# A change to a kernel

A Trainium2 kernel in raw Bass for eight cores. Each change is traced through the code before it is run; then its result is given, and at the end why.

## The inputs

From the reference program:

~~~python
D_MODEL = 1024
BATCH = 8
SEQ = 2048
DEPTH = 2
MIX_WIDTH = D_MODEL // 2
RET_HEADS = 4
RET_V_DIM = MIX_WIDTH // RET_HEADS
RET_QK_DIM = RET_V_DIM // 2
RET_CHUNK = 128
SC_WIDTH = MIX_WIDTH
SC_KERNEL = 3
CF_WIDTH = MIX_WIDTH
CF_KERNEL = 31
N_BRANCH = 3
D_FF = int(round(8 * D_MODEL / 3 / 256)) * 256
FFN_KERNEL = 3
ROPE_BASE = 10000.0
EPS = 1e-6
IN_SIZES = [RET_HEADS * RET_QK_DIM, RET_HEADS * RET_QK_DIM, MIX_WIDTH, MIX_WIDTH,
            SC_WIDTH, SC_WIDTH, SC_WIDTH, CF_WIDTH, CF_WIDTH, N_BRANCH * D_MODEL]
IN_WIDTH = sum(IN_SIZES)
def setup_inputs(seed: int = 0) -> dict:
    key = jax.random.key(seed)
    ks = jax.random.split(key, 20)
    f32 = jnp.float32
    def w(k, shape, fan_in):
        return jax.random.normal(k, shape, f32) * (fan_in ** -0.5)
    def gain(k, shape):
        return 1.0 + 0.02 * jax.random.normal(k, shape, f32)
    def small(k, shape):
        return 0.01 * jax.random.normal(k, shape, f32)
    L = DEPTH
    return {
        "x": jax.random.normal(ks[0], (BATCH, SEQ, D_MODEL), f32),
        "norm_mix_pre": gain(ks[1], (L, D_MODEL)),
        "norm_mix_post": gain(ks[2], (L, D_MODEL)),
        "norm_ffn_pre": gain(ks[3], (L, D_MODEL)),
        "norm_ffn_post": gain(ks[4], (L, D_MODEL)),
        "w_in": w(ks[5], (L, D_MODEL, IN_WIDTH), D_MODEL),
        "w_ret_out": w(ks[6], (L, MIX_WIDTH, D_MODEL), MIX_WIDTH),
        "sc_conv_w": w(ks[7], (L, SC_KERNEL, SC_WIDTH), SC_KERNEL),
        "w_sc_out": w(ks[8], (L, SC_WIDTH, D_MODEL), SC_WIDTH),
        "cf_conv_w": w(ks[9], (L, CF_KERNEL, CF_WIDTH), CF_KERNEL),
        "cf_conv_b": small(ks[10], (L, CF_WIDTH)),
        "cf_ln_g": gain(ks[11], (L, CF_WIDTH)),
        "cf_ln_b": small(ks[12], (L, CF_WIDTH)),
        "w_cf_out": w(ks[13], (L, CF_WIDTH, D_MODEL), CF_WIDTH),
        "w_o": w(ks[14], (L, D_MODEL, D_MODEL), D_MODEL),
        "w_up": w(ks[15], (L, D_MODEL, 2 * D_FF), D_MODEL),
        "ffn_conv_w": w(ks[16], (L, FFN_KERNEL, 2 * D_FF), FFN_KERNEL),
        "w_down": w(ks[17], (L, D_FF, D_MODEL), D_FF),
    }
~~~

## The kernel

This version passes the check below. Parts that the changes do not touch are left out, as marked.

~~~python
import numpy as np
import concourse.bass as bass
import concourse.mybir as mybir
from concourse.bass_utils import run_bass_kernel_spmd
F32 = mybir.dt.float32
BF16 = mybir.dt.bfloat16
AF = mybir.ActivationFunctionType
ALU = mybir.AluOpType
D = 1024
SEQ = 2048
NL = 2
NFF = 22
EPS = 1e-6
# ... lines 14 to 17 left out
C_ID, C_DM, C_XI, C_ZS, C_GC, C_DL = 0, 128, 640, 896, 1152, 1154
# ... lines 19 to 32 left out
    for name, kc, n in blocks:
# ... lines 34 to 70 left out
    for name, kc, n in blocks:
# ... lines 72 to 88 left out
    fw = np.asarray(inp["ffn_conv_w"][l], np.float32)
    pv[:, PV_FGW:PV_FGW + 66] = fw[:, :2816].reshape(3, NFF, 128).transpose(2, 1, 0).reshape(128, 66)
    pv[:, PV_FVW:PV_FVW + 66] = fw[:, 2816:].reshape(3, NFF, 128).transpose(2, 1, 0).reshape(128, 66)
    return pv
# ... lines 93 to 99 stand in the diff
    for h in range(4):
        dm = np.where(c >= m, gam[h] ** np.maximum(c - m, 0), 0.0) * 0.125
        sl_ = [0, 2, 1, 3][h]
        cst[:, C_DM + sl_ * 128:C_DM + (sl_ + 1) * 128] = dm
        cst[:, C_ZS + h * 64:C_ZS + (h + 1) * 64] = (0.125 * gam[h] ** (127 - np.arange(128)))[:, None]
    p = np.arange(128)
    for ch in range(2):
        hh = ch * 2 + p // 64
        xi = gam[hh][:, None] ** (np.arange(128)[None, :] + 1.0)
        cst[:, C_XI + ch * 128:C_XI + (ch + 1) * 128] = xi
        cst[:, C_GC + ch] = gam[hh] ** 128
# ... lines 111 to 114 left out
    rope = np.stack([np.cos(ang), sign * np.sin(ang)], axis=0)
    return cst.astype(np.float32), rope.astype(np.float32)
class Sem:
# ... lines 118 to 122 left out
    def inc(self, key, by=1):
        self.n += by
        self.at[key] = self.n
        return by
    def note(self, key):
        self.at[key] = self.n
# ... lines 129 to 131 left out
    def wait_ge(self, *a):
        return self
    def then_inc(self, *a):
        return self
# ... lines 136 to 139 left out
class Eng:
# ... lines 141 to 143 left out
    def wait_ge(self, sem, key):
        v = sem.count(key)
        if self.past.get(sem.name, 0) < v:
            self.past[sem.name] = v
            self.e.wait_ge(sem.h, v)
class Banks:
# ... lines 150 to 155 left out
        self.freed = [self.first] * 8
    def take(self, key, sem, freed_key, n=1):
        if n == 2:
            self.g += self.g % 2
        b = self.g % 8
        self.g += n
        free = self.freed[b:b + n]
        self.freed[b:b + n] = [(sem, freed_key)] * n
        self.at[key] = b
        return b, (free[0] if n == 1 else free)
def build():
# ... lines 167 to 172 left out
    cst_d = nc.dram_tensor("cst", [128, NCST], F32, kind="ExternalInput").ap()
    rope_d = nc.dram_tensor("rope", [2, 128, SEQ], F32, kind="ExternalInput").ap()
    out_d = nc.dram_tensor("out", [SEQ, D], F32, kind="ExternalOutput").ap()
    X = nc.alloc_sbuf_tensor("X", [128, 8, D], F32)
    HT = nc.alloc_sbuf_tensor("HT", [128, 8, 1024], BF16)
# ... lines 178 to 187 left out
    GH = nc.alloc_sbuf_tensor("GH", [128, NL, 4, 30], BF16)
# ... lines 189 to 192 left out
    NRM = nc.alloc_sbuf_tensor("NRM", [128, 4, 8], F32)
    HALF = nc.alloc_sbuf_tensor("HALF", [128, 4], F32)
    PS = nc.alloc_psum_tensor("PS", [128, 8, 512], F32)
    ARENA = nc.alloc_sbuf_tensor("arena", [128, 105 * 512], BF16)
    def place(kb, shape, dtype):
        n = int(np.prod(shape))
        o = int(kb * 512)
        a = ARENA[:, o:o + n * (2 if dtype == F32 else 1)]
        if dtype == F32:
            a = a.bitcast(F32)
        if len(shape) == 1:
            return a
        if len(shape) == 2:
            return a.rearrange("p (a b) -> p a b", a=shape[0])
        return a.rearrange("p (a b c) -> p a b c", a=shape[0], b=shape[1])
    ART, AST, ACFT = place(0, [4, 1024], BF16), place(8, [4, 1024], BF16), place(16, [4, 1024], BF16)
    QT, KT, QXT = place(24, [2, 1024], BF16), place(28, [2, 1024], BF16), place(32, [2, 1024], BF16)
    ROPE = [place(66, [2, 512], F32), place(36, [2, 512], F32)]
    T1, T2 = [place(40 + 2 * i, [512], F32) for i in range(2)], [place(44 + 2 * i, [512], F32) for i in range(2)]
    CX, SB = [place(48 + 2 * i, [512], F32) for i in range(2)], [place(48 + 2 * i, [512], F32) for i in range(2)]
    VB, SG = [place(52 + i, [512], BF16) for i in range(2)], [place(54 + i, [512], BF16) for i in range(2)]
    KZ, SMK = [place(56 + i, [256], BF16) for i in range(2)], [place(58 + i, [512], BF16) for i in range(2)]
    ON, AA = [place(60 + 2 * i, [512], F32) for i in range(2)], [place(64 + i, [512], BF16) for i in range(2)]
# ... lines 216 to 222 stand in the diff
    SGM = [place(40 + 2 * i, [512], F32) for i in range(3)]
    MM_, TM = [place(46 + 2 * i, [512], F32) for i in range(2)], [place(50 + 2 * i, [512], F32) for i in range(2)]
    WD, ACTT = place(0, [NFF, 1024], BF16), place(44, [NFF, 1024], BF16)
    ACC = [[place(88 + 8 * i + 4 * gv, [1024], F32) for gv in range(2)] for i in range(2)]
    PN = {"f": [place(76 + 4 * i, [1024], F32) for i in range(2)], "m": [place(88 + 4 * i, [1024], F32) for i in range(2)]}
    HN = {"f": [place(84 + 2 * i, [1024], BF16) for i in range(2)], "m": [place(96 + 2 * i, [1024], BF16) for i in range(2)]}
    SQ = {"f": [place(72 + 2 * i, [1024], BF16) for i in range(2)], "m": [place(100 + 2 * i, [1024], BF16) for i in range(2)]}
# ... lines 230 to 234 left out
    block_no = {b: i for i, b in enumerate(stream)}
# ... lines 236 to 244 left out
    def ring(s, name):
        lo, hi = lies[block_no[(s, name)]]
        return RING[:, lo // 2:hi // 2].rearrange("p (k n) -> p k n", n=offs[name][2])
    def before(s, i):
        return (s, i - 1) if i > 0 else (s - 2, 7)
    with nc.cleanup_on_exit():
# ... lines 251 to 257 left out
        pre_mm, qk_mm, ret_mm, sc_mm = Sem(nc, "pre_mm"), Sem(nc, "qk_mm"), Sem(nc, "ret_mm"), Sem(nc, "sc_mm")
        cf_mm, ln_mm, mrg_mm, y_mm, up_mm = Sem(nc, "cf_mm"), Sem(nc, "ln_mm"), Sem(nc, "mrg_mm"), Sem(nc, "y_mm"), Sem(nc, "up_mm")
        pre_act, ret_act, sc_act, cf_act = Sem(nc, "pre_act"), Sem(nc, "ret_act"), Sem(nc, "sc_act"), Sem(nc, "cf_act")
        ln_pool, ln_act, mrg_act, post_act, up_act = Sem(nc, "ln_pool"), Sem(nc, "ln_act"), Sem(nc, "mrg_act"), Sem(nc, "post_act"), Sem(nc, "up_act")
        cst_dve = Sem(nc, "cst_dve")
        pre_dve, qk_dve, ret_dve, sc_dve = Sem(nc, "pre_dve"), Sem(nc, "qk_dve"), Sem(nc, "ret_dve"), Sem(nc, "sc_dve")
        cf_dve, ln_dve, mrg_dve, post_dve = Sem(nc, "cf_dve"), Sem(nc, "ln_dve"), Sem(nc, "mrg_dve"), Sem(nc, "post_dve")
        up_dve = Sem(nc, "up_dve")
        pre_pool, post_pool, ret_pool, up_pool = Sem(nc, "pre_pool"), Sem(nc, "post_pool"), Sem(nc, "ret_pool"), Sem(nc, "up_pool")
# ... lines 267 to 271 left out
        banks = Banks((cst_in, "none"))
        def bank(key):
            return PS[:, banks.at[key], :]
# ... lines 275 to 282 left out
        def tensor_prog(pe):
            def block_ready(s, name):
                i = block_no[(s, name)]
                pe.wait_ge(ring_in[i % 8], i)
            def ht_ready(s, sub, t):
                pe.wait_ge(pre_act, (s, sub, t, "ht"))
            def transposes(s, sub, t, spare=None):
                k = (s, sub, t)
                if spare is None:
                    b, free = banks.take(("tr",) + k, pre_act, k + ("ht",))
                    pe.wait_ge(*free)
# ... lines 294 to 303 left out
            def qk(s):
                for pt in range(2):
                    for which in ("q", "k"):
                        W = ring(s, which)
                        block_ready(s, which)
                        ht_ready(s, "m", pt * 4 + 3)
                        for c in range(2):
                            for half in range(2):
                                key = (s, which, pt, c, half)
                                b, free = banks.take(("qk",) + key, qk_dve, key)
                                pe.wait_ge(*free)
# ... lines 315 to 322 left out
            def ret_front(s, i):
                l, hf = s % 2, s // 2
                n = hf * 8 + i
                tok = slice(i * 128, (i + 1) * 128)
# ... lines 327 to 330 left out
                b, free = banks.take(("v",) + k, ret_act, k + ("v",))
                pe.wait_ge(*free)
                for kc in range(8):
                    t = pe.e.matmul(PS[:, b, :], lhsT=HT[:, kc, tok], rhs=Wv[:, kc, :], start=kc == 0, stop=kc == 7)
                t.then_inc(ret_mm.h, ret_mm.inc(k + ("v",)))
                block_ready(s, "g")
                b, free = banks.take(("g",) + k, ret_act, k + ("g",))
                pe.wait_ge(*free)
                for kc in range(8):
                    t = pe.e.matmul(PS[:, b, :], lhsT=HT[:, kc, tok], rhs=Wg[:, kc, :], start=kc == 0, stop=kc == 7)
                t.then_inc(ret_mm.h, ret_mm.inc(k + ("g",)))
                b, free = banks.take(("kt",) + k, ret_dve, k + ("kz",))
                pe.wait_ge(*free)
                pe.wait_ge(qk_dve, (s, "rope", "k", i // 4, 1))
                for c in range(2):
                    t = pe.e.transpose(out=bank_b(("kt",) + k)[:, c * 128:(c + 1) * 128], in_=KT[:, c, tok], identity=IDB[:])
                t.then_inc(ret_mm.h, ret_mm.inc(k + ("kt",)))
                for ab in range(2):
                    b, free = banks.take(("s%d" % ab,) + k, ret_dve, k + ("sm%d" % ab,))
                    pe.wait_ge(*free)
                for h in range(4):
                    o = HS[h]
                    rows = slice((h % 2) * 64, (h % 2) * 64 + 64)
# ... lines 354 to 359 stand in the diff
                pe.wait_ge(ret_act, k + ("v",))
                pe.wait_ge(ret_dve, k + ("sm1",))
                if n > 0:
                    pe.wait_ge(ret_dve, before(s, i) + ("rb",))
                    pe.wait_ge(qk_dve, (s, "qx", i // 4))
                for h in range(4):
                    o = HS[h]
                    rows = slice((h % 2) * 64, (h % 2) * 64 + 64)
                    out = bank(("o%d" % (o // 2),) + k)[:, (o % 2) * 128:(o % 2) * 128 + 128]
                    t = pe.e.matmul(out, lhsT=SMK[i % 2][:, o * 128:(o + 1) * 128], rhs=VB[i % 2][:, h * 128:(h + 1) * 128],
                                    start=True, stop=n == 0)
                    if n > 0:
                        t = pe.e.matmul(out, lhsT=QXT[rows, h // 2, tok], rhs=RB[rows, l, h // 2, :], start=False, stop=True)
                t.then_inc(ret_mm.h, ret_mm.inc(k + ("o",)))
                if n < 15:
                    b, free = banks.take(("kv",) + k, ret_dve, k + ("rs",))
                    pe.wait_ge(*free)
                    pe.wait_ge(ret_dve, k + ("kz",))
                    for p in range(2):
                        t = pe.e.matmul(PS[:, b, p * 256:(p + 1) * 256], lhsT=KZ[i % 2][:, p * 128:(p + 1) * 128],
                                        rhs=VB[i % 2][:, p * 256:(p + 1) * 256], start=True, stop=True)
                    t.then_inc(ret_mm.h, ret_mm.inc(k + ("kv",)))
            def ret_tail(s, i):
                k = (s, i)
                b, free = banks.take(("at",) + k, ret_act, k + ("art",))
                pe.wait_ge(*free)
                pe.wait_ge(ret_dve, k + ("aa",))
                for k4 in range(4):
                    t = pe.e.transpose(out=bank_b(("at",) + k)[:, k4 * 128:(k4 + 1) * 128],
# ... lines 389 to 403 stand in the diff
                for pt in range(2):
                    for c in range(3):
                        key = (s, j, pt, c)
                        b, free = banks.take(("sc",) + key, sc_dve if c == 2 else sc_act, key)
                        pe.wait_ge(*free)
                        for kc in range(8):
                            t = pe.e.matmul(PS[:, b, :], lhsT=W[:, kc, c * 128:(c + 1) * 128],
                                            rhs=HT[:, kc, pt * 512:(pt + 1) * 512], start=kc == 0, stop=kc == 7)
                        t.then_inc(sc_mm.h, sc_mm.inc(key))
                sc_mm.note(("block", block_no[(s, "sc%d" % j)]))
            def sc_tail(s, j):
                for pt in range(2):
                    key = (s, j, pt, "u")
                    b, free = banks.take(("sc",) + key, sc_dve, key)
                    pe.wait_ge(*free)
                    pe.wait_ge(sc_dve, (s, j, 1, 2))
                    for t3 in range(3):
                        t = pe.e.matmul(PS[:, b, :], lhsT=DGS[j % 2][:, t3, :], rhs=PJ[j % 2][:, pt * 512 + t3:pt * 512 + t3 + 512],
                                        start=t3 == 0, stop=t3 == 2)
                    t.then_inc(sc_mm.h, sc_mm.inc(key))
            def sc(s):
                sc_front(s, 0)
                for j in range(4):
                    if j < 3:
# ... lines 428 to 449 stand in the diff
                        b, free = banks.take(("cf",) + key, cf_act, (s, j, pt, "csq"))
                        pe.wait_ge(*free)
                        pe.wait_ge(sh_in[j], s)
                        pe.wait_ge(cf_dve, (s, "wt"))
                        for p in range(8):
                            for c in range(4):
                                t = pe.e.matmul(PS[c * 32:(c + 1) * 32, b, :], lhsT=WT[:, j, c * 8 + p, :],
                                                rhs=SH[j][:, c, pt * 512 + 4 * p:pt * 512 + 4 * p + 512], start=p == 0, stop=p == 7)
                        t.then_inc(cf_mm.h, cf_mm.inc(key))
            def ln(s):
                for what, src in (("m", CB), ("e2", CSQ)):
                    key = (s, what)
                    b, free = banks.take(("ln",) + key, ln_act if what == "m" else ln_dve, (s, "msq") if what == "m" else (s, "var"), 2)
                    for f in free:
                        pe.wait_ge(*f)
                    for pt in range(2):
                        pe.wait_ge(cf_act, (s, 3, pt, "csq"))
# ... lines 467 to 469 left out
            def merge(s):
                AB = [ART, AST, ACFT]
                for f in range(8):
                    W = ring(s, "gb%d" % f)
# ... lines 474 to 476 left out
                    for pt in range(2):
                        sl = slice(pt * 512, (pt + 1) * 512)
                        for br in range(3):
                            key = (s, f, pt, br)
                            b, free = banks.take(("mg",) + key, mrg_act, key)
                            pe.wait_ge(*free)
# ... lines 483 to 486 left out
                            b, free = banks.take(("my",) + key, mrg_dve, key)
                            pe.wait_ge(*free)
# ... lines 489 to 499 left out
            def wo(s):
                for t in range(8):
                    k = (s, "f", t)
                    pe.wait_ge(mrg_dve, (s, 7, t // 4, 2, "mt"))
                    b, free = banks.take(("y",) + k, post_dve, k + ("t",), 2)
# ... lines 505 to 517 left out
            def up(s):
                def take(j):
                    at = []
                    for gv in range(2):
                        b, free = banks.take(("up", s, j, gv), up_dve, (s, j, gv), 2)
                        for f in free:
                            pe.wait_ge(*f)
                        at.append(b)
                    return at
                def half(at, j, gv, pt):
                    W = ring(s, "up%d" % j)
# ... lines 529 to 559 left out
            def down(s):
                for t in range(8):
                    k = (s + 1, "m", t)
                    b, free = banks.take(("y",) + k, post_dve, k + ("t",), 2)
# ... lines 564 to 588 left out
        def scalar_prog(act):
            def square_y(k):
# ... lines 591 to 593 left out
                act.e.activation(out=SQ[k[1]][t % 2], in_=pair(("y",) + k), func=AF.Square, scale=1.0 / 32.0,
                                 accum_out=NRM[:, 0, t:t + 1]).then_inc(post_act.h, post_act.inc(k))
            def square_x(k):
# ... lines 597 to 602 left out
                act.e.activation(out=HN[sub][t % 2], in_=X[:, t, :], func=AF.Square, scale=1.0 / 32.0,
                                 accum_out=NRM[:, 2, t:t + 1]).then_inc(pre_act.h, pre_act.inc(k + ("ss",)))
# ... lines 605 to 621 left out
            def ret_front(s, i):
                k = (s, i)
                act.wait_ge(ret_mm, k + ("v",))
                act.wait_ge(ret_mm, (s, i - 2, "kv"))
                act.e.activation(out=VB[i % 2], in_=bank(("v",) + k), func=AF.Copy).then_inc(ret_act.h, ret_act.inc(k + ("v",)))
# ... lines 627 to 632 stand in the diff
                    a = act.e.activation(out=ON[i % 2][:, h * 128:(h + 1) * 128],
                                         in_=bank(("o%d" % (o // 2),) + k)[:, (o % 2) * 128:(o % 2) * 128 + 128],
                                         func=AF.Identity, scale=SM[:, 4 + h:5 + h], bias=SM[:, 12 + h:13 + h])
                a.then_inc(ret_act.h, ret_act.inc(k + ("on",)))
            def ret_tail(s, i):
                k = (s, i)
                act.wait_ge(ret_mm, k + ("at",))
                act.e.activation(out=ART[:, :, i * 128:(i + 1) * 128], in_=bank_b(("at",) + k).rearrange("p (k n) -> p k n", n=128),
                                 func=AF.Copy).then_inc(ret_act.h, ret_act.inc(k + ("art",)))
            def sc_front(s, j):
                for pt in range(2):
                    key = (s, j, pt)
                    act.wait_ge(sc_mm, key + (0,))
                    act.wait_ge(sc_dve, (s, j - 2, pt, "u"))
                    act.e.activation(out=BJ[j % 2][:, pt * 512:(pt + 1) * 512], in_=bank(("sc",) + key + (0,)), func=AF.Copy
                                     ).then_inc(sc_act.h, sc_act.inc(key + (0,)))
                    act.wait_ge(sc_mm, key + (1,))
# ... lines 650 to 663 stand in the diff
                        key = (s, j, pt)
                        sl = slice(pt * 512, (pt + 1) * 512)
                        act.wait_ge(cf_mm, key + ("u",))
                        act.e.activation(out=CB[:, j, sl], in_=bank(("cf",) + key + ("u",)), func=AF.Identity, bias=bias
                                         ).then_inc(cf_act.h, cf_act.inc(key + ("cb",)))
                        act.e.activation(out=CSQ[:, j, sl], in_=bank(("cf",) + key + ("u",)), func=AF.Square, bias=bias
                                         ).then_inc(cf_act.h, cf_act.inc(key + ("csq",)))
# ... lines 671 to 674 left out
            def ln_root(s):
# ... lines 676 to 678 left out
                act.e.activation(out=RSTD, in_=RSTD, func=AF.Exp, scale=-0.5).then_inc(ln_act.h, ln_act.inc((s, "rstd")))
            def ln_silu(s, j):
                l = s % 2
                act.wait_ge(ln_pool, (s, j))
                act.e.activation(out=ACFT[:, j, :], in_=LNT[j % 2], func=AF.Silu, scale=PV[:, l, PV_LNG + j:PV_LNG + j + 1],
                                 bias=PV[:, l, PV_LNB + j:PV_LNB + j + 1]).then_inc(ln_act.h, ln_act.inc((s, "c", j)))
            def merge(s):
                for f in range(8):
                    for pt in range(2):
                        for br in range(3):
# ... lines 689 to 695 stand in the diff
                    for gv, col in ((0, PV_FGW), (1, PV_FVW)):
                        key = (s, j, gv)
                        act.wait_ge(up_mm, key)
                        act.wait_ge(up_pool, (s, j - 2))
                        c = col + j * 3 + 2
                        a = act.e.activation(out=ACC[j % 2][gv], in_=pair(("up",) + key), func=AF.Copy, scale=PV[:, l, c:c + 1])
                        if hf == 0:
# ... lines 703 to 706 left out
            for t in range(8):
                square_x((0, "m", t))
                if t >= 1:
                    evict((0, "m", t - 1))
# ... lines 711 to 721 stand in the diff
                ln_root(s)
                for j in range(4):
                    if j < 3:
                        sc_front(s, j + 1)
# ... lines 726 to 730 left out
        def vector_prog(dve):
            def post_gain(k):
# ... lines 733 to 736 left out
                dve.e.tensor_tensor(out=PN[sub][t % 2], in0=pair(("y",) + k), in1=GPOST[:], op=ALU.mult
                                    ).then_inc(post_dve.h, post_dve.inc(k + ("t",)))
            def post_add(k):
                s, sub, t = k
                dve.wait_ge(post_pool, k)
                dve.wait_ge(post_dve, k + ("t",))
                dve.e.scalar_tensor_tensor(out=X[:, t, :], in0=PN[sub][t % 2], scalar=NRM[:, 1, t:t + 1], in1=X[:, t, :],
                                           op0=ALU.mult, op1=ALU.add).then_inc(post_dve.h, post_dve.inc(k + ("x",)))
            def pre(k):
# ... lines 746 to 748 left out
                dve.e.scalar_tensor_tensor(out=HN[sub][t % 2], in0=X[:, t, :], scalar=NRM[:, 3, t:t + 1], in1=GPRE[:],
                                           op0=ALU.mult, op1=ALU.mult).then_inc(pre_dve.h, pre_dve.inc(k + ("hn",)))
# ... lines 751 to 758 left out
            def qk(s):
                for pt in range(2):
                    dve.wait_ge(rope_in[pt], s)
                    rp = ROPE[pt]
                    for which in ("q", "k"):
                        dst = QT if which == "q" else KT
                        for c in range(2):
                            key = (s, which, pt, c)
                            dve.wait_ge(qk_mm, key + (0,))
                            dve.e.tensor_tensor(out=T1[c], in0=bank(("qk",) + key + (0,)), in1=rp[:, 0, :], op=ALU.mult
                                                ).then_inc(qk_dve.h, qk_dve.inc(key + (0,)))
                            dve.wait_ge(qk_mm, key + (1,))
                            dve.e.tensor_tensor(out=T2[c], in0=bank(("qk",) + key + (1,)), in1=rp[:, 1, :], op=ALU.mult
                                                ).then_inc(qk_dve.h, qk_dve.inc(key + (1,)))
                            dve.wait_ge(qk_dve, key + (1,))
                            dve.e.tensor_tensor(out=dst[:, c, pt * 512:(pt + 1) * 512], in0=T1[c], in1=T2[c], op=ALU.add
                                                ).then_inc(qk_dve.h, qk_dve.inc((s, "rope", which, pt, c)))
                            if which == "q":
                                dve.wait_ge(qk_dve, (s, "rope", which, pt, c))
                                for r4 in range(4):
                                    cs = slice(pt * 512 + r4 * 128, pt * 512 + (r4 + 1) * 128)
                                    t = dve.e.tensor_tensor(out=QXT[:, c, cs], in0=QT[:, c, cs],
                                                            in1=CST[:, C_XI + c * 128:C_XI + (c + 1) * 128], op=ALU.mult)
                                t.then_inc(qk_dve.h, qk_dve.inc((s, "qx", pt)))
            def ret_front(s, i):
                l, hf = s % 2, s // 2
                n = hf * 8 + i
                k = (s, i)
                dve.wait_ge(ret_mm, k + ("kt",))
                dve.wait_ge(ret_mm, (s, i - 2, "kv"))
                dve.e.tensor_tensor(out=KZ[i % 2], in0=bank_b(("kt",) + k)[:, 0:256], in1=zsfull, op=ALU.mult
                                    ).then_inc(ret_dve.h, ret_dve.inc(k + ("kz",)))
                dve.wait_ge(ret_mm, k + ("s",))
                dve.wait_ge(ret_mm, (s, i - 2, "o"))
                for ab in range(2):
# ... lines 794 to 799 stand in the diff
                        dve.wait_ge(ret_dve, ("state", s))
                    else:
                        dve.wait_ge(ret_dve, (s, i - 1, "rb"))
                    for p in range(2):
                        for jj in range(2):
                            rows = slice(jj * 64, (jj + 1) * 64)
                            t = dve.e.scalar_tensor_tensor(
                                out=RS[rows, l, p, :], in0=RS[rows, l, p, :], scalar=CST[rows, C_GC + p:C_GC + p + 1],
                                in1=bank(("kv",) + k)[rows, p * 256 + jj * 128:p * 256 + (jj + 1) * 128], op0=ALU.mult, op1=ALU.add)
                    t.then_inc(ret_dve.h, ret_dve.inc(k + ("rs",)))
                    dve.wait_ge(ret_dve, k + ("rs",))
                    dve.wait_ge(ret_mm, k + ("o",))
                    dve.e.tensor_copy(out=RB[:, l], in_=RS[:, l]).then_inc(ret_dve.h, ret_dve.inc(k + ("rb",)))
                dve.wait_ge(ret_mm, k + ("o",))
                dve.wait_ge(ret_act, (s, i - 1, "on"))
                for h in range(4):
                    o = HS[h]
                    t = dve.e.bn_stats(out=SM[:, 40 + h * 6:46 + h * 6],
                                       in_=bank(("o%d" % (o // 2),) + k)[:, (o % 2) * 128:(o % 2) * 128 + 128])
                t.then_inc(ret_dve.h, ret_dve.inc(k + ("bst",)))
                dve.wait_ge(ret_dve, k + ("bst",))
# ... lines 821 to 826 stand in the diff
                dve.e.scalar_tensor_tensor(out=SM[:, 12:16], in0=mv3[:, :, 0], scalar=-1.0, in1=SM[:, 4:8], op0=ALU.mult, op1=ALU.mult
                                           ).then_inc(ret_dve.h, ret_dve.inc(k + ("nmr",)))
                dve.wait_ge(ret_act, k + ("on",))
                dve.wait_ge(ret_act, k + ("g",))
                dve.wait_ge(ret_mm, (s, i - 2, "at"))
                dve.e.tensor_tensor(out=AA[i % 2], in0=ON[i % 2], in1=SG[i % 2], op=ALU.mult).then_inc(ret_dve.h, ret_dve.inc(k + ("aa",)))
            def sc_front(s, j):
                l, hf = s % 2, s // 2
                P = PJ[j % 2]
                dve.wait_ge(sc_mm, (s, j - 2, 1, "u"))
                if hf == 0:
# ... lines 838 to 841 left out
                for t3 in range(3):
                    c = PV_SCW + j * 3 + t3
                    dve.e.tensor_scalar(out=DGS[j % 2][:, t3, :], in0=ident_f, scalar1=PV[:, l, c:c + 1], scalar2=None, op0=ALU.mult)
                for pt in range(2):
# ... lines 846 to 848 left out
                    dve.e.tensor_tensor(out=P[:, 2 + pt * 512:2 + (pt + 1) * 512], in0=bank(("sc",) + key + (2,)), in1=CX[pt], op=ALU.mult
# ... lines 850 to 852 left out
            def sc_tail(s, j):
                for pt in range(2):
                    key = (s, j, pt)
                    dve.wait_ge(sc_mm, key + ("u",))
                    dve.wait_ge(sc_act, key + (0,))
                    dve.e.tensor_tensor(out=AST[:, j, pt * 512:(pt + 1) * 512], in0=bank(("sc",) + key + ("u",)),
                                        in1=BJ[j % 2][:, pt * 512:(pt + 1) * 512], op=ALU.mult
                                        ).then_inc(sc_dve.h, sc_dve.inc(key + ("u",)))
# ... lines 861 to 886 stand in the diff
                dve.wait_ge(ln_mm, (s, "e2"))
                dve.wait_ge(ln_act, (s, "msq"))
                dve.e.scalar_tensor_tensor(out=RSTD, in0=pair(("ln", s, "e2")), scalar=EPS, in1=RSTD, op0=ALU.add, op1=ALU.subtract
# ... lines 890 to 895 left out
            def merge(s):
                for f in range(8):
                    for pt in range(2):
                        m = MM_[pt]
                        for br in range(3):
                            key = (s, f, pt, br)
# ... lines 902 to 908 stand in the diff
                                dve.e.tensor_tensor(out=m, in0=m, in1=TM[0], op=ALU.add).then_inc(mrg_dve.h, mrg_dve.inc(key + ("m",)))
                            elif br == 2:
                                dve.wait_ge(mrg_dve, (s, f, pt, 1, "m"))
                                dve.e.tensor_tensor(out=MT[:, f, pt * 512:(pt + 1) * 512], in0=m, in1=TM[1], op=ALU.add
                                                    ).then_inc(mrg_dve.h, mrg_dve.inc(key + ("mt",)))
            def halos(s):
# ... lines 915 to 919 left out
                dve.e.tensor_tensor(out=HC[:, :, :, 1], in0=h[:, :, :, 1], in1=w[:, :, :, 0], op=ALU.mult)
                dve.e.tensor_tensor(out=HC[:, :, :, 0], in0=h[:, :, :, 1], in1=w[:, :, :, 1], op=ALU.mult)
                dve.e.tensor_tensor(out=HCT[:], in0=h[:, :, :, 0], in1=w[:, :, :, 0], op=ALU.mult
                                    ).then_inc(up_dve.h, up_dve.inc((s, "halo0")))
                dve.wait_ge(up_dve, (s, "halo0"))
                dve.e.tensor_tensor(out=HC[:, :, :, 0], in0=HC[:, :, :, 0], in1=HCT[:], op=ALU.add
                                    ).then_inc(up_dve.h, up_dve.inc((s, "halo")))
            def up(s):
                l, hf = s % 2, s // 2
# ... lines 929 to 931 left out
                for j in range(NFF):
                    for gv, col in ((0, PV_FGW), (1, PV_FVW)):
# ... lines 934 to 937 left out
                        dve.e.scalar_tensor_tensor(out=acc[:, 1:1024], in0=u[:, 0:1023], scalar=PV[:, l, c + 1:c + 2], in1=acc[:, 1:1024],
                                                   op0=ALU.mult, op1=ALU.add).then_inc(up_dve.h, up_dve.inc(key + (1,)))
# ... lines 940 to 942 left out
                        if hf == 1:
                            v.then_inc(up_dve.h, up_dve.inc(key + (0,)))
                            dve.wait_ge(up_dve, key + (0,))
                            v = dve.e.tensor_tensor(out=acc[:, 0:2], in0=acc[:, 0:2], in1=HC[:, gv, j, :], op=ALU.add)
                        v.then_inc(up_dve.h, up_dve.inc(key))
                up_dve.note(("halos", s))
            dve.e.memset(RS[:], 0.0)
            dve.e.memset(RB[:], 0.0).then_inc(ret_dve.h, ret_dve.inc(("state", 0)))
            ret_dve.note(("state", 1))
            dve.wait_ge(cst_in, "cst")
# ... lines 953 to 955 left out
                pre((0, "m", t))
            dve.wait_ge(pv_in, "pv")
            for s in range(NS):
# ... lines 959 to 969 stand in the diff
                    if j < 3:
                        sc_front(s, j + 1)
                    ln_center(s, j)
# ... lines 973 to 977 left out
        def pool_prog(pool):
            loaded = [0]
            def used(i):
                name = stream[i][1]
                if name in ("q", "k"):
                    return qk_mm, ("block", i)
                if name in ("v", "g"):
                    return ret_mm, ("block", i)
# ... lines 986 to 989 left out
                if name.startswith("gb"):
                    return mrg_mm, ("block", i)
                if name.startswith("wo"):
                    return y_mm, ("block", i)
                return up_mm, ("block", i)
            def load(i):
                s, name = stream[i]
                o, kc, n = offs[name]
# ... lines 998 to 1002 left out
                pool.e.dma_start(out=RING[:, lo // 2:hi // 2].rearrange("p (a b) -> p a b", b=512),
                                 in_=wst_d[s % 2, :, o:o + kc * n].rearrange("p (a b) -> p a b", b=512)
                                 ).then_inc(ring_in[i % 8].h, ring_in[i % 8].inc(i, 16))
            def load_after(done):
# ... lines 1007 to 1020 stand in the diff
                root(NRM[:, 3, t:t + 1], NRM[:, 2, t:t + 1], 1, pre_pool, k)
            def boundary(s, sub):
                for t in range(8):
# ... lines 1024 to 1030 left out
            load_after(-1)
            for t in range(8):
                root_x((0, "m", t))
            for s in range(NS):
# ... lines 1035 to 1040 stand in the diff
                    load_after(b)
                for j in range(4):
                    load_after(block_no[(s, "sc%d" % j)])
                    pool.wait_ge(ln_dve, (s, "d", j))
                    pool.wait_ge(ln_act, (s, "rstd"))
                    pool.e.tensor_tensor(out=LNT[j % 2], in0=LNT[j % 2], in1=RSTD, op=ALU.mult).then_inc(ln_pool.h, ln_pool.inc((s, j)))
                for f in range(8):
                    load_after(block_no[(s, "gb%d" % f)])
                boundary(s, "f")
                load_after(block_no[(s, "wo1")])
                for j in range(NFF):
                    if j > 0:
                        load_after(block_no[(s, "up%d" % (j - 1))])
                    if j % 2 == 1:
                        c = j // 2
                        o = offs["wd%d" % c][0]
                        pool.wait_ge(y_mm, ("block", block_no[(s, "wo1")]))
# ... lines 1058 to 1066 left out
        def sync_prog(sp):
# ... lines 1068 to 1079 left out
            def rope(s, pt):
# ... lines 1081 to 1084 left out
            sp.e.dma_start(out=CST[:], in_=cst_d).then_inc(cst_in.h, cst_in.inc("cst", 16))
# ... lines 1086 to 1091 left out
            for s in range(NS):
                sp.wait_ge(pre_dve, (s, "m", 7, "hn"))
                gains(s, "f")
                for j in range(4):
                    sp.wait_ge(cf_dve, (s, j, "gh"))
# ... lines 1097 to 1140 left out
def kernel(**inputs):
# ... lines 1142 to 1149 left out
    cst, rope = make_consts()
# ... lines 1151 to 1154 left out
~~~

## The check

Each version is built for the chip and then run in the instruction-level simulator with its race detector on. The run must end, and the outputs must be finite and agree with the reference within bounds. A version can fail by a data race, a semaphore race, a deadlock, NaN or inf, wrong values, a read of memory that it has not written, or a refusal by the build. The simulator fills memory that was never written with NaN and refuses most reads of bytes that still belong to an earlier tile.

## Change 1, to the kernel above

~~~diff
--- before.py
+++ after.py
@@ -93,7 +93,7 @@
 def make_consts():
     cst = np.zeros((128, NCST), np.float64)
     cst[:, C_ID:C_ID + 128] = np.eye(128)
-    cst[:, C_DL:C_DL + 32] = np.tile(np.eye(32), (4, 1))
+    cst[:, C_DL:C_DL + 32] = np.tile(0.5 * np.eye(32), (4, 1))
     gam = 1.0 - np.exp2(-5.0 - np.arange(4))
     m = np.arange(128)[:, None]
     c = np.arange(128)[None, :]
@@ -216,7 +216,7 @@
     PJ, BJ = [place(66 + 3 * i, [1026], BF16) for i in range(2)], [place(72 + 2 * i, [1024], BF16) for i in range(2)]
     DGS = [place(76 + i, [3, 128], BF16) for i in range(2)]
     G, CB, CSQ = place(78, [4, 1056], BF16), place(24, [4, 1024], BF16), place(32, [4, 1024], BF16)
-    SH = [place(kb, [4, 1052], BF16) for kb in (88, 96.25, 52, 60.25)]
+    SH = [place(kb, [4, 1052], BF16) for kb in (88, 96.25, 66, 8)]
     WT = place(40, [4, 32, 32], BF16)
     MU, RSTD, LNT = place(88, [1024], F32), place(92, [1024], F32), [place(96 + 4 * i, [1024], F32) for i in range(2)]
     MT = place(24, [8, 1024], BF16)
@@ -354,6 +354,11 @@
                     t = pe.e.matmul(bank(("s%d" % (o // 2),) + k)[:, (o % 2) * 128:(o % 2) * 128 + 128],
                                     lhsT=KT[rows, h // 2, tok], rhs=QT[rows, h // 2, tok], start=True, stop=True)
                 t.then_inc(ret_mm.h, ret_mm.inc(k + ("s",)))
+            def ret_out(s, i):
+                l, hf = s % 2, s // 2
+                n = hf * 8 + i
+                tok = slice(i * 128, (i + 1) * 128)
+                k = (s, i)
                 for ab in range(2):
                     b, free = banks.take(("o%d" % ab,) + k, ret_act, k + ("on",))
                     pe.wait_ge(*free)
@@ -389,15 +394,16 @@
                                        in_=AA[i % 2][:, k4 * 128:(k4 + 1) * 128], identity=IDB[:])
                 t.then_inc(ret_mm.h, ret_mm.inc(k + ("at",)))
             def ret(s):
-                ret_front(s, 0)
                 for i in range(8):
-                    if i < 7:
-                        ret_front(s, i + 1)
-                        if i == 6:
-                            for name in ("v", "g"):
-                                ret_mm.note(("block", block_no[(s, name)]))
-                    ret_tail(s, i)
-                ret_mm.note(("end", s))
+                    ret_front(s, i)
+                    if i == 7:
+                        for name in ("v", "g"):
+                            ret_mm.note(("block", block_no[(s, name)]))
+                    if i >= 1:
+                        ret_tail(s, i - 1)
+                    cf_front(s, i // 2, i % 2)
+                    ret_out(s, i)
+                ret_tail(s, 7)
             def sc_front(s, j):
                 W = ring(s, "sc%d" % j)
                 block_ready(s, "sc%d" % j)
@@ -428,22 +434,22 @@
                         sc_front(s, j + 1)
                     sc_tail(s, j)
                 sc_mm.note(("end", s))
+            def cf_front(s, j, pt):
+                W = ring(s, "cf%d" % j)
+                block_ready(s, "cf%d" % j)
+                for c in range(2):
+                    key = (s, j, pt, c)
+                    b, free = banks.take(("cf",) + key, cf_dve, (s, j, pt))
+                    if c == 1:
+                        banks.freed[b] = (cf_act, key)
+                    pe.wait_ge(*free)
+                    for kc in range(8):
+                        t = pe.e.matmul(PS[:, b, :], lhsT=W[:, kc, c * 128:(c + 1) * 128],
+                                        rhs=HT[:, kc, pt * 512:(pt + 1) * 512], start=kc == 0, stop=kc == 7)
+                    t.then_inc(cf_mm.h, cf_mm.inc(key))
+                if pt == 1:
+                    cf_mm.note(("block", block_no[(s, "cf%d" % j)]))
             def cf(s):
-                for j in range(4):
-                    W = ring(s, "cf%d" % j)
-                    block_ready(s, "cf%d" % j)
-                    for pt in range(2):
-                        for c in range(2):
-                            key = (s, j, pt, c)
-                            b, free = banks.take(("cf",) + key, cf_dve, (s, j, pt))
-                            if c == 1:
-                                banks.freed[b] = (cf_act, key)
-                            pe.wait_ge(*free)
-                            for kc in range(8):
-                                t = pe.e.matmul(PS[:, b, :], lhsT=W[:, kc, c * 128:(c + 1) * 128],
-                                                rhs=HT[:, kc, pt * 512:(pt + 1) * 512], start=kc == 0, stop=kc == 7)
-                            t.then_inc(cf_mm.h, cf_mm.inc(key))
-                    cf_mm.note(("block", block_no[(s, "cf%d" % j)]))
                 for j in range(4):
                     for pt in range(2):
                         key = (s, j, pt, "u")
@@ -627,6 +633,8 @@
                 act.wait_ge(ret_mm, k + ("g",))
                 act.wait_ge(ret_dve, (s, i - 2, "aa"))
                 act.e.activation(out=SG[i % 2], in_=bank(("g",) + k), func=AF.Silu).then_inc(ret_act.h, ret_act.inc(k + ("g",)))
+            def ret_norm(s, i):
+                k = (s, i)
                 act.wait_ge(ret_dve, k + ("nmr",))
                 for h in range(4):
                     o = HS[h]
@@ -650,14 +658,14 @@
                     act.wait_ge(sc_dve, (s, j - 1, pt, 2))
                     act.e.activation(out=CX[pt], in_=bank(("sc",) + key + (1,)), func=AF.Copy
                                      ).then_inc(sc_act.h, sc_act.inc(key + (1,)))
+            def cf_front(s, j, pt):
+                key = (s, j, pt, 1)
+                act.wait_ge(cf_mm, key)
+                if j > 0:
+                    act.wait_ge(cf_dve, (s, j - 1, pt))
+                act.e.activation(out=SB[pt], in_=bank(("cf",) + key), func=AF.Tanh, scale=0.5).then_inc(cf_act.h, cf_act.inc(key))
             def cf(s):
-                l, hf = s % 2, s // 2
-                for j in range(4):
-                    for pt in range(2):
-                        key = (s, j, pt, 1)
-                        act.wait_ge(cf_mm, key)
-                        act.wait_ge(cf_dve, (s, j - 1, pt))
-                        act.e.activation(out=SB[pt], in_=bank(("cf",) + key), func=AF.Sigmoid).then_inc(cf_act.h, cf_act.inc(key))
+                l = s % 2
                 for j in range(4):
                     bias = PV[:, l, PV_CFB + j:PV_CFB + j + 1]
                     for pt in range(2):
@@ -689,7 +697,7 @@
                             key = (s, f, pt, br)
                             act.wait_ge(mrg_mm, key + ("g",))
                             act.wait_ge(mrg_dve, (s,) + ((f, 0, br) if pt else (f - 1, 1, br)))
-                            act.e.activation(out=SGM[br], in_=bank(("mg",) + key), func=AF.Sigmoid).then_inc(mrg_act.h, mrg_act.inc(key))
+                            act.e.activation(out=SGM[br], in_=bank(("mg",) + key), func=AF.Tanh, scale=0.5).then_inc(mrg_act.h, mrg_act.inc(key))
             def up(s):
                 l, hf = s % 2, s // 2
                 for j in range(NFF):
@@ -711,11 +719,14 @@
             evict((0, "m", 7))
             act.wait_ge(pv_in, "pv")
             for s in range(NS):
-                ret_front(s, 0)
                 for i in range(8):
-                    if i < 7:
-                        ret_front(s, i + 1)
-                    ret_tail(s, i)
+                    ret_front(s, i)
+                    if i >= 1:
+                        ret_norm(s, i - 1)
+                        ret_tail(s, i - 1)
+                    cf_front(s, i // 2, i % 2)
+                ret_norm(s, 7)
+                ret_tail(s, 7)
                 cf(s)
                 ln_mean(s)
                 sc_front(s, 0)
@@ -794,6 +805,10 @@
                     dve.e.tensor_tensor(out=SMK[i % 2][:, ab * 256:(ab + 1) * 256], in0=bank(("s%d" % ab,) + k)[:, 0:256],
                                         in1=dmask[:, ab * 256:(ab + 1) * 256], op=ALU.mult
                                         ).then_inc(ret_dve.h, ret_dve.inc(k + ("sm%d" % ab,)))
+            def ret_state(s, i):
+                l, hf = s % 2, s // 2
+                n = hf * 8 + i
+                k = (s, i)
                 if n < 15:
                     dve.wait_ge(ret_mm, k + ("kv",))
                     if i == 0:
@@ -821,6 +836,8 @@
                 for h in range(4):
                     t = dve.e.bn_aggr(out=SM[:, 20 + h * 2:22 + h * 2], in_=SM[:, 40 + h * 6:46 + h * 6])
                 t.then_inc(ret_dve.h, ret_dve.inc(k + ("mv",)))
+            def ret_norm(s, i):
+                k = (s, i)
                 mv3 = SM[:, 20:28].rearrange("p (h t) -> p h t", t=2)
                 dve.wait_ge(ret_dve, k + ("mv",))
                 dve.wait_ge(ret_pool, k + ("rstd",))
@@ -861,26 +878,26 @@
             def cf_taps(s):
                 l = s % 2
                 dve.wait_ge(cf_mm, (s - 1, 3, 1, "u"))
+                dve.wait_ge(qk_dve, (s, "rope", "k", 1, 1))
                 for j in range(4):
                     w = PV[:, l, PV_CFW + j * 32:PV_CFW + (j + 1) * 32]
                     t = dve.e.tensor_tensor(out=WT[:, j], in0=CST[:, C_DL:C_DL + 32].unsqueeze(1).to_broadcast([128, 32, 32]),
                                             in1=w.unsqueeze(2).to_broadcast([128, 32, 32]), op=ALU.mult)
                 t.then_inc(cf_dve.h, cf_dve.inc((s, "wt")))
-            def cf(s):
+            def cf_front(s, j, pt):
                 l, hf = s % 2, s // 2
-                cf_taps(s)
-                for j in range(4):
+                if pt == 0:
                     dve.e.memset(G[:, j, 1054:1056], 0.0)
                     if hf == 0:
-                        dve.e.memset(G[:, j, 0:30], 0.0).then_inc(cf_dve.h, cf_dve.inc((s, j, "h")))
+                        dve.e.memset(G[:, j, 0:30], 0.0)
                     else:
-                        dve.e.tensor_copy(out=G[:, j, 0:30], in_=GH[:, l, j, :]).then_inc(cf_dve.h, cf_dve.inc((s, j, "h")))
-                    for pt in range(2):
-                        key = (s, j, pt)
-                        dve.wait_ge(cf_mm, key + (0,))
-                        dve.wait_ge(cf_act, key + (1,))
-                        dve.e.tensor_tensor(out=G[:, j, 30 + pt * 512:30 + (pt + 1) * 512], in0=bank(("cf",) + key + (0,)), in1=SB[pt],
-                                            op=ALU.mult).then_inc(cf_dve.h, cf_dve.inc(key))
+                        dve.e.tensor_copy(out=G[:, j, 0:30], in_=GH[:, l, j, :])
+                key = (s, j, pt)
+                dve.wait_ge(cf_mm, key + (0,))
+                dve.wait_ge(cf_act, key + (1,))
+                dve.e.scalar_tensor_tensor(out=G[:, j, 30 + pt * 512:30 + (pt + 1) * 512], in0=SB[pt], scalar=1.0, in1=bank(("cf",) + key + (0,)),
+                                           op0=ALU.add, op1=ALU.mult).then_inc(cf_dve.h, cf_dve.inc(key))
+                if pt == 1:
                     dve.wait_ge(cf_dve, (s, j, 1))
                     dve.e.tensor_copy(out=GH[:, l, j, :], in_=G[:, j, 1024:1054]).then_inc(cf_dve.h, cf_dve.inc((s, j, "gh")))
             def ln_var(s):
@@ -902,7 +919,7 @@
                             dve.wait_ge(mrg_mm, key + ("y",))
                             dve.wait_ge(mrg_act, key)
                             out = m if br == 0 else TM[br - 1]
-                            dve.e.tensor_tensor(out=out, in0=bank(("my",) + key), in1=SGM[br], op=ALU.mult
+                            dve.e.scalar_tensor_tensor(out=out, in0=SGM[br], scalar=1.0, in1=bank(("my",) + key), op0=ALU.add, op1=ALU.mult
                                                 ).then_inc(mrg_dve.h, mrg_dve.inc(key))
                             dve.wait_ge(mrg_dve, key)
                             if br == 1:
@@ -959,11 +976,14 @@
                 if s >= 2:
                     ret_dve.at[("state", s)] = ret_dve.count((s - 2, 7, "rb"))
                 qk(s)
-                ret_front(s, 0)
+                cf_taps(s)
                 for i in range(8):
-                    if i < 7:
-                        ret_front(s, i + 1)
-                cf(s)
+                    ret_front(s, i)
+                    if i >= 1:
+                        ret_norm(s, i - 1)
+                    cf_front(s, i // 2, i % 2)
+                    ret_state(s, i)
+                ret_norm(s, 7)
                 ln_var(s)
                 sc_front(s, 0)
                 for j in range(4):
@@ -1007,14 +1027,14 @@
                 while loaded[0] < len(stream) and max(over[loaded[0]], loaded[0] - 8) <= done:
                     load(loaded[0])
                     loaded[0] += 1
-            def root(dst, src, n, sem, key):
-                pool.e.tensor_scalar(out=dst, in0=src, scalar1=EPS, scalar2=None, op0=ALU.add).then_inc(sem.h, sem.inc(key + ("eps",)))
+            def root(dst, src, n, sem, key, eps=EPS):
+                pool.e.tensor_scalar(out=dst, in0=src, scalar1=eps, scalar2=None, op0=ALU.add).then_inc(sem.h, sem.inc(key + ("eps",)))
                 pool.wait_ge(sem, key + ("eps",))
                 pool.e.tensor_tensor(out=dst, in0=dst, in1=HALF[:, 0:n], op=ALU.pow).then_inc(sem.h, sem.inc(key))
             def root_y(k):
                 t = k[2]
                 pool.wait_ge(post_act, k)
-                root(NRM[:, 1, t:t + 1], NRM[:, 0, t:t + 1], 1, post_pool, k)
+                root(NRM[:, 1, t:t + 1], NRM[:, 0, t:t + 1], 1, post_pool, k, 4 * EPS if k[1] == "f" else EPS)
             def root_x(k):
                 t = k[2]
                 pool.wait_ge(pre_act, k + ("ss",))
@@ -1035,6 +1055,8 @@
                 load_after(block_no[(s, "q")])
                 load_after(block_no[(s, "k")])
                 for i in range(8):
+                    if i >= 2 and i % 2 == 0:
+                        load_after(block_no[(s, "cf%d" % (i // 2 - 1))])
                     pool.wait_ge(ret_dve, (s, i, "mv"))
                     root(SM[:, 4:8], SM[:, 20:28].rearrange("p (h t) -> p h t", t=2)[:, :, 1], 4, ret_pool, (s, i, "rstd"))
                 for b in range(block_no[(s, "v")], block_no[(s, "cf3")] + 1):
~~~

### Trace

1. Hunks in order.
   - `C_DL` constant halved.
   - `SH[2]` moves to 66 KiB and `SH[3]` to 8 KiB.
   - PE: `ret_out` split off; the `ret` loop interleaves `cf_front`; the `ret_mm` note `("end", s)` goes; `cf` keeps only the convolutions.
   - ACT: `ret_norm` and `cf_front` split off, with Tanh at scale 0.5. Merge gates also become Tanh.
   - DVE: `ret_state`, `ret_norm` and `cf_front` split off. `cf_taps` is hoisted behind a wait on rope. Products become `(SB+1)*y`.
   - Pool: `root` takes `eps`. `load_after` of cf blocks is inserted in the ret loop at i = 2, 4, 6.

2. Arithmetic. `(tanh(x/2)+1)*a` is 2·sigmoid(x)·a, so G and GH double. WT is built from 0.5·eye, so the convolution is unchanged. MT doubles, so wo's output doubles and its mean square is 4·ms. `4 * EPS if k[1] == "f"` gives (4(ms+eps))^-0.5, half the old root, and half times double cancels. The values agree.

3. Operands. `scalar_tensor_tensor` takes SB or SGM from SBUF and one bank from PSUM. The Trainium skill's PSUM page allows VectorE at most one PSUM tensor input, so the form is legal.

4. `SH[3]` spans 8 to 16.22 KiB, over AST (8–16) and the start of ACFT. AST is written in `sc_tail` after `sc_mm` key `u`, issued by PE after the convolutions. PE matmuls complete in program order by the tensor-engine page, so the reads are over. ACFT is written after `ln_pool`, later again. WD (0–44) was read by down(s-1), before HT of s was ready.

5. `SH[2]` spans 66 to 74.22 KiB, over ROPE[0], PJ and part of BJ. Its DMA waits `sp.wait_ge(cf_dve, (s, j, "gh"))`, after `qk(s)` on DVE. PJ is next written after `ln_var`, which waits `ln_mm` e2, so the convolutions have finished. BJ is written after an `sc_mm` of this s.

6. WT (40–48) covers T1 and T2. The added wait on `(s, "rope", "k", 1, 1)` names the last add that reads them. G (78–86.25) and SB (48–52) touch no ret buffer: VB starts at 52 and AA ends at 66. The removed "h" increment is followed on the same DVE queue by "gh". Whether any line read `("end", s)` or `"h"` is left out.

7. Bank order for iteration i≥1 with n < 15 is V G K S0 S1 AT(i-1) C0 C1 O0 O1 KV, eleven takes. Eight takes back these reuse S0(i-1), S1(i-1), AT(i-2), C0(i-1), C1(i-1), O0(i-1), O1(i-1), KV(i-1), V, G, K. AT(i-1) needs "on" of i-1, which ACT does after `ret_front(i)` alone. C1 needs "rs" of i-1, done in DVE iteration i-1. O0 needs "v" of i. There is no cycle here, provided Pool supplies each rstd.

8. SM reuse: could Pool overwrite SM[4:8] while ACT normalises i-1? `ret_state(i)` follows DVE `ret_norm(i-1)`, which waits `ret_act` "on". Pool waits "mv" of i. Ordered.

9. Pool next. `load_after(done)` contains no wait: it loads while `max(over[loaded[0]], loaded[0] - 8) <= done`. The waits on `used(...)` must then be inside `load`, whose lines 998–1002 are left out. `used` for v and g is `ret_mm, ("block", i)`, now noted at PE iteration 7.

10. What is loaded at i = 2? The old PE order and `range(block_no[(s, "v")], block_no[(s, "cf3")] + 1)` suggest the stream q, k, v, g, cf0–cf3, sc0–sc3; the stream's own lines are left out. With q at 0, k is 1, v is 2, cf0 is 4, sc1 is 9 and sc2 is 10. `load_after(k)` reaches sc1 at most, since sc2 has 10-8 = 2. The first block left has a bound of at least v.

11. `load_after(cf0)` admits bounds up to 4, v and g among them. In a ring filled in order, the first block left lies over v or has v eight blocks back; a 6 KiB sc block cannot reach past the 8 KiB v to cf0. Its load then waits for v's last use.

12. Follow that wait. Pool stops at i = 2, before `pool.wait_ge(ret_dve, (s, i, "mv"))` and before rstd(2). DVE `ret_norm(2)` waits `ret_pool` rstd of 2, so nmr(2), on(2) and aa(2) never come. PE at i = 3 runs `ret_front(3)`, then `ret_tail(2)`, where `pe.wait_ge(ret_dve, k + ("aa",))` blocks. V's block note needs `ret_front(7)`, which PE cannot reach. Pool waits on PE and PE on Pool. The old code called `load_after` for v only after all eight roots.

13. If `load` waited only on a later block such as cf0, the wait could be met by iteration 1 with v and g still being read; that would be a race over the ring. Which blocks lie over which is left out, but step 11 puts v first.

14. Ranking: the Pool–PE cycle at i = 2 of the first step comes first and holds on every schedule, given the inferred stream order. The ring race is the alternative. Arena moves, banks and scaling close. The forecast is a deadlock, less than certain because the load's own waits are unprinted.

Verdict before the run: it deadlocks (chance of passing: 36 in 100).

### Result

The version deadlocked.

~~~text
DeadlockException: Deadlock detected!
simulate(): machine quiescent with 5 timeline(s) still parked — deadlock:
  Core 0: DVE waits for PL, PL waits for PE, PE waits for ACT, ACT waits for DVE.
  Core 0: DVE is stuck at I-15776 (EventSemaphore, just before kernel.py:844): ret_pool (Sem165) is 5 and must be >= 7. PL I-19541 (TensorScalarPtr, kernel.py:1031) would add 1, but comes 4 instructions after I-19537, where PL is stuck; 59 more instructions would add to it.
  Core 0: PL is stuck at I-19537 (EventSemaphore, just before kernel.py:1023): ret_mm (Sem137) is 24 and must be >= 52. PE I-541 (Matmult, kernel.py:393) would add 1, but comes 5 instructions after I-536, where PE is stuck; 197 more instructions would add to it.
  Core 0: PE is stuck at I-536 (EventSemaphore, just before kernel.py:393): ret_act (Sem145) is 12 and must be >= 13. ACT I-13192 (Activation, kernel.py:641) would add 1, but comes 4 instructions after I-13188, where ACT is stuck; 115 more instructions would add to it.
  Core 0: ACT is stuck at I-13188 (EventSemaphore, just before kernel.py:641): ret_dve (Sem156) is 29 and must be >= 30. DVE I-15777 (TensorScalarPtr, kernel.py:844) would add 1, but comes 1 instruction after I-15776, where DVE is stuck; 255 more instructions would add to it.
  Core 0: SP is stuck at I-20823 (EventSemaphore, just before kernel.py:1121): cf_dve (Sem158) is 5 and must be >= 7. DVE I-15782 (TensorScalarPtr, kernel.py:898) would add 1, but comes 6 instructions after I-15776, where DVE is stuck; 46 more instructions would add to it.
~~~

## Trying a fix

Step 12 holds. `ret_mm` 52 is the v/g note in PE iteration 7; PE stands at 24, awaiting on(2), `ret_act` 13. ACT lacks nmr(2), `ret_dve` 30; DVE lacks rstd(2), `ret_pool` 7. Pool must finish all eight roots first, so the inserted `load_after` goes.

~~~diff
--- before.py
+++ after.py
@@ -1056,6 +1056,4 @@
                 load_after(block_no[(s, "k")])
                 for i in range(8):
-                    if i >= 2 and i % 2 == 0:
-                        load_after(block_no[(s, "cf%d" % (i // 2 - 1))])
                     pool.wait_ge(ret_dve, (s, i, "mv"))
                     root(SM[:, 4:8], SM[:, 20:28].rearrange("p (h t) -> p h t", t=2)[:, :, 1], 4, ret_pool, (s, i, "rstd"))
~~~

With no load between the roots, rstd(2) follows mv(2) and the circle opens; v and g are reloaded over only after their note. The risk is cf1 to cf3: they must already be in the ring after `load_after` of k. Likely they are, lying over q and k in stage 0, since PE passed cf1 once. A race in the moved arena places could still have been hidden, but the printed waits order them. Chance of passing: 83 in 100.

The patched version passed the check.

The pass confirms that the cycle is gone in the simulator; no chip was run. The patch cures it and gives up the early loads. "Pool must finish all eight roots first" is false: PE's `ret_front(7)` needs the roots of trips 0 to 5, so the i = 6 call closes no such cycle. "Likely they are" guessed at left-out lines: cf1 to cf3 do arrive without the calls, but their place over q and k stays unshown.

## Why change 1 failed

A queue must not wait for another engine's use of a block while that use needs a value the queue issues later. The rule follows from program order on Pool and PE. Before the change, Pool's loop held only the eight roots, and the loads held back for v and g came after it. A chip would hang too: the cycle consists of semaphore waits emitted by the code.

The trace in hindsight. The forecast of a deadlock was right, by the right cause. Steps 9 to 12 decided it. Step 12 is false in one place: PE "blocks" at `pe.wait_ge(ret_dve, k + ("aa",))`. PE stops one wait earlier, at `pe.wait_ge(*free)`, on the `on` of trip 2; step 7's own bank list gives that reuse. The `aa` wait would have blocked next. Step 7's list holds only from i = 2: trip 0 has no AT take, so at i = 1 V, G and K reuse K(0), S0(0) and S1(0). The deadlock does not turn on this.

Steps 9 to 11 and 13 rested on the unprinted waits in `load`, the stream order and the ring layout. The message confirms a wait inside `load` and fits the v and g note. Step 13's ring race did not occur. The patched version's pass supports the banks, arena moves and scaling together, in simulation.

To carry over. When a load is moved into a loop on a queue that also produces a value for that loop, find which block's last use the load waits for, and check that the use does not need a value that the same queue issues only after that load.
